# A change to a kernel

A Trainium2 kernel in Tile. Each change is traced through the code before it is run; then its result is given, and at the end why.

## The inputs

From the reference program:

~~~python
D_MODEL = 1024
BATCH = 1
SEQ = 2048
DEPTH = 1
HEAD_DIM = 64
D_MIX = D_MODEL
D_SB = D_MIX // 2
SB_HEADS = D_SB // HEAD_DIM
D_CONV = D_MIX // 4
CONV_GROUPS = D_CONV // HEAD_DIM
CONV_WIDTH = 3
D_POOL = D_MIX - D_SB - D_CONV
POOL_WINDOWS = (2, 4, 8, 16)
POOL_GROUPS = len(POOL_WINDOWS)
POOL_GROUP_DIM = D_POOL // POOL_GROUPS
D_IN = 3 * D_SB + 3 * D_CONV + D_POOL
SPLITS = (D_SB, 2 * D_SB, 3 * D_SB, 3 * D_SB + D_CONV, 3 * D_SB + 2 * D_CONV, 3 * D_SB + 3 * D_CONV)
D_FF = 4 * D_MODEL
Q_BLOCK = 128
DEEPNORM_ALPHA = (2 * DEPTH) ** 0.25
DEEPNORM_BETA = (8 * DEPTH) ** -0.25
LN_EPS = 1e-5
RMS_EPS = 1e-6
kernel_name = "hybrid_sb_attn_shortconv_pool_deepnorm"
_drawn_inputs = setup_inputs
def setup_inputs(seed: int = 0) -> dict:
    key = jax.random.key(seed)
    ks = jax.random.split(key, 16)
    f32 = jnp.float32
    x = jax.random.normal(ks[0], (BATCH, SEQ, D_MODEL), f32)
    w_in = jax.random.normal(ks[1], (DEPTH, D_MODEL, D_IN), f32) * D_MODEL ** -0.5
    conv_w = jax.random.normal(ks[2], (DEPTH, CONV_WIDTH, D_CONV), f32) * CONV_WIDTH ** -0.5
    pool_w = jax.random.normal(ks[3], (DEPTH, POOL_GROUPS, POOL_GROUP_DIM, POOL_GROUP_DIM), f32) * POOL_GROUP_DIM ** -0.5
    pool_scale = 1.0 + 0.1 * jax.random.normal(ks[4], (DEPTH, D_POOL), f32)
    mix_norm_g = 1.0 + 0.02 * jax.random.normal(ks[5], (DEPTH, D_MIX), f32)
    w_o = jax.random.normal(ks[6], (DEPTH, D_MIX, D_MODEL), f32) * (D_MIX ** -0.5) * DEEPNORM_BETA
    ln1_g = 1.0 + 0.02 * jax.random.normal(ks[7], (DEPTH, D_MODEL), f32)
    ln1_b = 0.02 * jax.random.normal(ks[8], (DEPTH, D_MODEL), f32)
    w_up = jax.random.normal(ks[9], (DEPTH, D_MODEL, D_FF), f32) * D_MODEL ** -0.5
    w_down = jax.random.normal(ks[10], (DEPTH, D_FF, D_MODEL), f32) * (D_FF ** -0.5) * DEEPNORM_BETA
    ln2_g = 1.0 + 0.02 * jax.random.normal(ks[11], (DEPTH, D_MODEL), f32)
    ln2_b = 0.02 * jax.random.normal(ks[12], (DEPTH, D_MODEL), f32)
    return {"x": x, "w_in": w_in, "conv_w": conv_w, "pool_w": pool_w,
            "pool_scale": pool_scale, "mix_norm_g": mix_norm_g, "w_o": w_o,
            "ln1_g": ln1_g, "ln1_b": ln1_b, "w_up": w_up, "w_down": w_down,
            "ln2_g": ln2_g, "ln2_b": ln2_b}
def setup_inputs(seed=0):
    import zlib
    import numpy as np
    out = dict(_drawn_inputs(seed))
    spreads = {}
    factors = {'mix_norm_g': 5.837, 'ln1_g': 2.741, 'ln1_b': 2.841, 'ln2_g': 2.829, 'ln2_b': 2.887}
    for name, (base, spread) in spreads.items():
        noise = np.random.default_rng([zlib.crc32(name.encode()), seed]).standard_normal(out[name].shape)
        drawn = base * np.exp(spread * noise) if base else spread * noise
        out[name] = __import__('jax').numpy.asarray(drawn.astype(out[name].dtype))
    for name, factor in factors.items():
        out[name] = (out[name] * factor).astype(out[name].dtype)
    return out
~~~

## The kernel

This version passes the check below.

~~~python
from contextlib import ExitStack
import heapq
import numpy as np
import concourse.bass as bass
import concourse.tile as tile
from concourse import mybir
from concourse.masks import make_identity
F = mybir.dt.float32
R = mybir.dt.float32r
AF = mybir.ActivationFunctionType
ALU = mybir.AluOpType
ENG = mybir.EngineType
PSUM = bass.MemoryType.PSUM
DRAM = bass.MemoryType.DRAM
P = 128
S = 2048
D = 1024
DFF = 4096
CH = 512
NC = S // CH
HEADS = 8
HD = 64
ND = D // P
HALF = 1024
NT = HALF // P
ALPHA = 2.0 ** 0.25
LN_EPS = 1e-5
RMS_EPS = 1e-6
WINDOWS = (2, 4, 8, 16)
MM = 0.22
FILL = (8, 8, 7, 7)
class Pace:
    def __init__(self):
        self.now, self.seq, self.heap = 0.0, 0, []
    def after(self, delay, fn):
        heapq.heappush(self.heap, (self.now + delay, self.seq, fn))
        self.seq += 1
    def step(self, dt):
        self.now += dt
        while self.heap and self.heap[0][0] <= self.now:
            heapq.heappop(self.heap)[2]()
    def flush(self):
        while self.heap:
            self.step(0.2)
class Kernel:
    def __init__(self, nc, tc, A, out):
        self.nc, self.tc, self.A, self.out = nc, tc, A, out
        self.pace = Pace()
        self.done = set()
        self.extra_busy = False
    def build(self):
        nc, tc = self.nc, self.tc
        with ExitStack() as ctx:
            const = ctx.enter_context(tc.tile_pool(name="const", bufs=1))
            dram = ctx.enter_context(tc.tile_pool(name="dram", bufs=1, space=DRAM))
            nc.scalar.preload_act_table_set("natural_log_exp_and_others")
            self.ident = const.tile([P, P], F, name="ident")
            make_identity(nc, self.ident)
            self.eps_ln = const.tile([P, 1], F, name="eps_ln")
            nc.vector.memset(self.eps_ln, LN_EPS)
            self.eps_rms = const.tile([P, 1], F, name="eps_rms")
            nc.vector.memset(self.eps_rms, RMS_EPS)
            def scratch(shape, name, n):
                return [[dram.tile(shape, F, name=f"{name}{c}_{i}") for i in range(n)] for c in range(NC)]
            self.qscr = scratch([2, HD, CH], "qscr", HEADS)
            self.kscr = scratch([2, HD, CH], "kscr", HEADS)
            self.vscr = scratch([4, P, 4, P], "vscr", 2)
            self.mscr = scratch([P, CH], "mscr", ND)
            self.x1scr = scratch([P, D], "x1scr", 4)
            self.tscr = scratch([P, 4, ND, P], "tscr", 2)
            with ExitStack() as c1:
                self.mixers(c1)
            with ExitStack() as c2:
                self.feed_forward(c2)
    def hi(self, dst, src, scale=None):
        if scale is None:
            self.nc.scalar.copy(dst, src)
        else:
            self.nc.scalar.activation(dst, src, AF.Identity, scale=scale)
    def lo(self, dst, src, hi, scale=None, eng=None):
        eng = eng or self.nc.vector
        if scale is None:
            eng.tensor_tensor(dst, src, hi.bitcast(F), ALU.subtract)
        else:
            eng.scalar_tensor_tensor(dst, src, scale, hi.bitcast(F), ALU.mult, ALU.subtract)
    def rsqrt(self, pool, var, eps, eps_t, shape, tag):
        nc = self.nc
        y = pool.tile(shape, F, name=f"{tag}y", tag=f"{tag}y", bufs=1)
        t = pool.tile(shape, F, name=f"{tag}t", tag=f"{tag}t", bufs=1)
        def first():
            nc.scalar.activation(y, var, AF.Ln, bias=eps_t)
            nc.scalar.activation(y, y, AF.Exp, scale=-0.5)
            nc.scalar.activation(t, y, AF.Square)
        def second():
            nc.vector.scalar_tensor_tensor(t, var, eps, t, ALU.add, ALU.mult)
            nc.vector.tensor_scalar(t, t, -0.5, 1.5, ALU.mult, ALU.add)
        return y, t, first, second
    def bcast(self, pool, name):
        t = pool.tile([P, D], F, name=name)
        self.nc.sync.dma_start(t, self.A[name].partition_broadcast(P))
        return t
    def layer_norm(self, pool, t, g, b, eng, then=None):
        nc = self.nc
        st = pool.tile([P, 2, 6], F, name="st", tag="st", bufs=2)
        mv = pool.tile([P, 2], F, name="mv", tag="mv", bufs=2)
        y, n, first, second = self.rsqrt(pool, mv[:, 1:2], LN_EPS, self.eps_ln, [P, 1], "ln")
        def stats():
            for i in range(2):
                nc.vector.bn_stats(st[:, i, :], t[:, i * 512:(i + 1) * 512])
            nc.vector.bn_aggr(mv, st)
        def apply():
            second()
            nc.vector.tensor_tensor(y, y, n, ALU.mult)
            nc.vector.tensor_scalar(t, t, mv[:, 0:1], y, ALU.subtract, ALU.mult)
            eng.tensor_tensor(t, t, g, ALU.mult)
            eng.tensor_tensor(t, t, b, ALU.add)
            if then:
                then()
        if then is None:
            stats()
            first()
            apply()
        else:
            stats()
            self.pace.after(1.5, first)
            self.pace.after(3.0, apply)
    def extra(self, fn):
        if self.extra_busy:
            self.pace.after(0.4, lambda: self.extra(fn))
            return
        self.extra_busy = True
        def free():
            self.extra_busy = False
        fn(self.ppd.tile([P, CH], F, name="dn", tag="dn", bufs=2), free)
    def mm(self, out, lhsT, rhs, start, stop):
        self.nc.tensor.matmul(out, lhsT, rhs, start=start, stop=stop)
    def mixers(self, ctx):
        nc, tc, A = self.nc, self.tc, self.A
        self.pa = p = ctx.enter_context(tc.tile_pool(name="att", bufs=1, reuse_waits="tile"))
        self.ppa = ctx.enter_context(tc.tile_pool(name="attps", bufs=1, space=PSUM, reuse_waits="tile"))
        self.ppd = ctx.enter_context(tc.tile_pool(name="denseps", bufs=1, space=PSUM, reuse_waits="tile"))
        self.blk = p.tile([P, P], F, name="blk")
        nc.vector.memset(self.blk, 0.0)
        nc.vector.memset(self.blk[0:HD, 0:HD], 1.0 / HD)
        nc.vector.memset(self.blk[HD:P, HD:P], 1.0 / HD)
        self.gain = p.tile([P, ND], F, name="gain")
        nc.sync.dma_start(self.gain, A["mix_g"])
        with tc.manual_schedule(engines={ENG.PE, ENG.Activation, ENG.DVE, ENG.Pool}):
            fill = self.dense()
            def pull(n):
                for _ in range(n):
                    if next(fill, None) is None:
                        self.pace.step(MM)
            def need(keys):
                tries = 0
                while not all(k in self.done for k in keys):
                    pull(1)
                    tries += 1
                    assert tries < 100000
            for n in self.attention(need):
                pull(n)
            for worked in fill:
                if not worked:
                    self.pace.step(MM)
            self.pace.flush()
    def rms(self, m, j, c, pool, who):
        nc, pace = self.nc, self.pace
        sq = pool.tile([P, CH], F, name=f"sq{who}")
        def square():
            nc.gpsimd.tensor_tensor(sq, m, m, ALU.mult)
            pace.after(2.5, lambda: self.extra(product))
        def product(ps, free):
            self.mm(ps, self.blk, sq, True, True)
            y, t, first, second = self.rsqrt(pool, ps, RMS_EPS, self.eps_rms, [P, CH], f"rms{who[0]}")
            def rest():
                second()
                free()
                nc.vector.scalar_tensor_tensor(y, m, self.gain[:, j:j + 1], y, ALU.mult, ALU.mult)
                nc.vector.tensor_tensor(y, y, t, ALU.mult)
                nc.sync.dma_start(self.mscr[c][j], y)
                self.done.add(("mix", c, j))
            pace.after(0.9, first)
            pace.after(2.7, rest)
        square()
    def dense(self):
        nc, tc, A, pace = self.nc, self.tc, self.A, self.pace
        with ExitStack() as ctx:
            pd = ctx.enter_context(tc.tile_pool(name="dense", bufs=1, reuse_waits="tile"))
            cw = pd.tile([P, 2, 3], F, name="cw")
            nc.sync.dma_start(cw, A["conv_w"])
            psc = pd.tile([P, 2], F, name="psc")
            nc.sync.dma_start(psc, A["pool_scale"])
            rcount = pd.tile([P, 2, 16], F, name="rcount")
            nc.sync.dma_start(rcount, A["rcount"])
            pw = []
            for i in range(2):
                w = pd.tile([P, P], F, name=f"pw{i}")
                nc.vector.memset(w, 0.0)
                nc.sync.dma_start(w[0:HD, 0:HD], A["pool_w"][2 * i])
                nc.sync.dma_start(w[HD:P, HD:P], A["pool_w"][2 * i + 1])
                pw.append(w)
            ucar = pd.tile([P, 2, 2], F, name="ucar")
            nc.vector.memset(ucar, 0.0)
            pcar = pd.tile([P, 2, 15], F, name="pcar")
            nc.vector.memset(pcar, 0.0)
            self.d = dict(pd=pd, cw=cw, psc=psc, rcount=rcount, pw=pw, ucar=ucar, pcar=pcar)
            groups = []
            for cs in ((0, 1), (2, 3)):
                for g in range(2):
                    groups += [("k", 2 + g, cs), ("q", g, cs), ("v", 4 + g, cs)]
            for c in range(NC):
                groups += [("c", 7, (c,)), ("h", 8, (c,)), ("b", 6, (c,)), ("p", 9, (c,))]
            loads = [0, 1, 2, 3, 0, 1, 2, 3]
            last = {}
            seq = []
            for gi, (kind, _, cs) in enumerate(groups):
                for c in cs:
                    lx = c if kind in "kqv" else 4 + c
                    last[lx] = (gi, c)
                    seq.append(lx)
            weights, xs = {}, {}
            def load_w(gi, urgent=False):
                src = A["w_in"][groups[gi][1]]
                hi, lo = [], []
                for half in range(2):
                    raw = pd.tile([P, 4, 256], F, name="wraw", tag="wraw", bufs=2)
                    nc.sync.dma_start(raw, src[half])
                    h = pd.tile([P, 4, 256], R, name="wh", tag="wh", bufs=4)
                    l = pd.tile([P, 4, 256], R, name="wl", tag="wl", bufs=4)
                    def split_hi(h=h, raw=raw):
                        self.hi(h, raw)
                    def split_lo(h=h, l=l, raw=raw, half2=0):
                        s = slice(2 * half2, 2 * half2 + 2)
                        self.lo(l[:, s], raw[:, s], h[:, s], eng=nc.gpsimd)
                    if urgent:
                        split_hi()
                        split_lo()
                        split_lo(half2=1)
                    else:
                        t0 = 3.5 + 4.0 * half
                        pace.after(t0, split_hi)
                        pace.after(t0 + 0.8, split_lo)
                        pace.after(t0 + 2.0, lambda f=split_lo: f(half2=1))
                    hi.append(h)
                    lo.append(l)
                weights[gi] = (hi, lo)
            def load_x(lx, urgent=False):
                c = loads[lx]
                xh, xl = [], []
                for d in range(ND):
                    raw = pd.tile([P, CH], F, name="xraw", tag="xraw", bufs=2)
                    nc.sync.dma_start(raw, A["xt"][c, d])
                    h = pd.tile([P, CH], R, name="xh", tag="xh", bufs=2 * ND)
                    l = pd.tile([P, CH], R, name="xl", tag="xl", bufs=2 * ND)
                    if urgent:
                        self.hi(h, raw)
                        self.lo(l, raw, h)
                    else:
                        t0 = 2.5 + 1.3 * d
                        pace.after(t0, lambda h=h, raw=raw: self.hi(h, raw))
                        pace.after(t0 + 0.7, lambda h=h, l=l, raw=raw: self.lo(l, raw, h, eng=nc.gpsimd))
                    xh.append(h)
                    xl.append(l)
                xs[lx] = (xh, xl)
            load_w(0, True)
            load_x(0, True)
            load_w(1)
            load_x(1)
            for gi, (kind, g, cs) in enumerate(groups):
                if gi not in weights:
                    load_w(gi)
                hi, lo = weights.pop(gi)
                for ci, c in enumerate(cs):
                    if ci == len(cs) - 1 and gi + 1 < len(groups) and gi + 1 not in weights:
                        load_w(gi + 1)
                    lx = c if kind in "kqv" else 4 + c
                    xh, xl = xs[lx]
                    for e in range(2):
                        ps = self.ppd.tile([P, CH], F, name="dn", tag="dn", bufs=2)
                        if kind == "v":
                            pv = ps.rearrange("p (j e) -> p j e", j=2)
                            for j in range(2):
                                ts = slice((2 * e + j) * P, (2 * e + j + 1) * P)
                                for d in range(ND):
                                    wh, wl = hi[d // 4][:, d % 4, :], lo[d // 4][:, d % 4, :]
                                    yield self.tick(pv[:, j, :], xh[d][:, ts], wh, d == 0, False, 0.5)
                                    yield self.tick(pv[:, j, :], xh[d][:, ts], wl, False, False, 0.5)
                                    yield self.tick(pv[:, j, :], xl[d][:, ts], wh, False, d == ND - 1, 0.5)
                        else:
                            es = slice(e * P, (e + 1) * P)
                            for d in range(ND):
                                wh, wl = hi[d // 4][:, d % 4, es], lo[d // 4][:, d % 4, es]
                                yield self.tick(ps, wh, xh[d], d == 0, False)
                                yield self.tick(ps, wh, xl[d], False, False)
                                yield self.tick(ps, wl, xh[d], False, d == ND - 1)
                        self.evacuate(kind, g, c, e, ps)
                    if last[lx] == (gi, c) and lx + 2 < len(loads):
                        load_x(lx + 2)
            while len([k for k in self.done if k[0] == "mix" and k[2] >= 4]) < 16:
                yield None
        with ExitStack() as ctx:
            pe = ctx.enter_context(tc.tile_pool(name="oproj", bufs=1, reuse_waits="tile"))
            yield from self.project_out(pe)
            while pace.heap:
                yield None
    def tick(self, out, lhsT, rhs, start, stop, cost=1.0):
        self.mm(out, lhsT, rhs, start, stop)
        self.pace.step(MM * cost)
        return True
    def evacuate(self, kind, g, c, e, ps):
        nc, pace, d = self.nc, self.pace, self.d
        pd = d["pd"]
        if kind == "v":
            vst = pd.tile([P, 2, 4, P], R, name="vst", tag="vst", bufs=1)
            pv = ps.rearrange("p (j h x) -> p j h x", j=2, h=4)
            vh, vl = vst[:, :, :, 0:HD], vst[:, :, :, HD:P]
            def low():
                self.lo(vl, pv, vh)
                for j in range(2):
                    nc.sync.dma_start(self.vscr[c][g - 4][:, :, 2 * e + j, :].rearrange("h p x -> p h x"),
                                      vst.bitcast(F)[:, j])
                if e == 1:
                    self.done.add(("v", c, g - 4))
            pace.after(0.3, lambda: self.hi(vh, pv))
            pace.after(1.1, low)
        elif kind in "qk":
            scr, scale = (self.qscr, -0.125) if kind == "q" else (self.kscr, None)
            h = pd.tile([P, CH], R, name="qh", tag="qh", bufs=1)
            l = pd.tile([P, CH], R, name="ql", tag="ql", bufs=1)
            pair = 2 * (g % 2) + e
            def low():
                self.lo(l, ps, h, scale)
                for hh in range(2):
                    t = scr[c][2 * pair + hh]
                    rows = slice(hh * HD, (hh + 1) * HD)
                    nc.sync.dma_start(t[0], h.bitcast(F)[rows])
                    nc.sync.dma_start(t[1], l.bitcast(F)[rows])
                self.done.add((kind, c, pair))
            pace.after(0.3, lambda: self.hi(h, ps, scale))
            pace.after(1.1, low)
        elif kind == "c":
            t = pd.tile([P, CH], F, name=f"cs{e}")
            d[f"cs{e}"] = t
            pace.after(0.3, lambda: nc.scalar.copy(t, ps))
        elif kind == "h":
            u = pd.tile([P, CH + 15], F, name="u", tag="pa", bufs=1)
            y, cw, ucar = d[f"cs{e}"], d["cw"], d["ucar"]
            def conv():
                nc.vector.tensor_copy(u[:, 0:2], ucar[:, e, :])
                nc.vector.tensor_tensor(u[:, 2:CH + 2], ps, y, ALU.mult)
                nc.vector.tensor_copy(ucar[:, e, :], u[:, CH:CH + 2])
                nc.vector.tensor_scalar(y, u[:, 0:CH], cw[:, e, 0:1], None, ALU.mult)
                nc.vector.scalar_tensor_tensor(y, u[:, 1:CH + 1], cw[:, e, 1:2], y, ALU.mult, ALU.add)
                nc.vector.scalar_tensor_tensor(y, u[:, 2:CH + 2], cw[:, e, 2:3], y, ALU.mult, ALU.add)
            pace.after(0.3, conv)
        elif kind == "b":
            y = d[f"cs{e}"]
            def gate():
                nc.vector.tensor_tensor(y, ps, y, ALU.mult)
                pace.after(1.2, lambda: self.rms(y, 4 + e, c, pd, f"b{e}"))
            pace.after(0.3, gate)
        else:
            self.pool_mixer(c, e, ps)
    def pool_mixer(self, c, i, ps):
        nc, pace, d = self.nc, self.pace, self.d
        pd, pcar, rcount = d["pd"], d["pcar"], d["rcount"]
        W = CH + 15
        a = pd.tile([P, W], F, name="pa", tag="pa", bufs=1)
        s1 = pd.tile([P, W], F, name="pb", tag="pb", bufs=1)
        s2 = pd.tile([P, W], F, name="pc", tag="pc", bufs=1)
        pl = pd.tile([P, CH], F, name=f"pl{i}")
        def evac():
            nc.vector.tensor_copy(a[:, 0:15], pcar[:, i, :])
            nc.scalar.copy(a[:, 15:W], ps)
        def sums():
            nc.vector.tensor_copy(pcar[:, i, :], a[:, CH:W])
            nc.gpsimd.tensor_tensor(s1[:, 1:W], a[:, 1:W], a[:, 0:W - 1], ALU.add)
            if i == 0:
                nc.gpsimd.tensor_tensor(s2[HD:P, 3:W], s1[HD:P, 3:W], s1[HD:P, 1:W - 2], ALU.add)
            else:
                nc.gpsimd.tensor_tensor(s2[:, 3:W], s1[:, 3:W], s1[:, 1:W - 2], ALU.add)
                nc.gpsimd.tensor_tensor(s1[:, 7:W], s2[:, 7:W], s2[:, 3:W - 4], ALU.add)
                nc.gpsimd.tensor_tensor(s2[HD:P, 15:W], s1[HD:P, 15:W], s1[HD:P, 7:W - 8], ALU.add)
        def pooled():
            k = 16 if c == 0 else 0
            for half, (s, w) in enumerate(((s1, WINDOWS[2 * i]), (s2, WINDOWS[2 * i + 1]))):
                r = slice(half * HD, (half + 1) * HD)
                if k:
                    nc.vector.tensor_tensor(pl[r, 0:k], s[r, 15:15 + k], rcount[r, i, :], ALU.mult)
                    nc.vector.tensor_tensor(pl[r, 0:k], pl[r, 0:k], a[r, 15:15 + k], ALU.subtract)
                nc.vector.scalar_tensor_tensor(pl[r, k:], s[r, 15 + k:W], 1.0 / w, a[r, 15 + k:W],
                                               ALU.mult, ALU.subtract)
        def product(po, free):
            self.mm(po, d["pw"][i], pl, True, True)
            def scaled():
                nc.scalar.activation(pl, po, AF.Identity, scale=d["psc"][:, i:i + 1])
                free()
            pace.after(0.9, scaled)
            pace.after(2.0, lambda: self.rms(pl, 6 + i, c, pd, f"b{i}"))
        wait = 5.5 if i else 3.0
        pace.after(0.3, evac)
        pace.after(1.0, sums)
        pace.after(1.0 + wait, pooled)
        pace.after(3.0 + wait, lambda: self.extra(product))
    def project_out(self, pe):
        nc, A, pace = self.nc, self.A, self.pace
        g1, b1 = self.bcast(pe, "ln1_g"), self.bcast(pe, "ln1_b")
        wo = ([], [])
        def load_mix(c):
            mh, ml = [], []
            for e in range(ND):
                raw = pe.tile([P, CH], F, name="mraw", tag="mraw", bufs=2)
                nc.sync.dma_start(raw, self.mscr[c][e])
                h = pe.tile([P, CH], R, name="mh", tag="mh", bufs=ND)
                l = pe.tile([P, CH], R, name="ml", tag="ml", bufs=ND)
                t0 = 3.0 + 1.3 * e
                pace.after(t0, lambda h=h, raw=raw: self.hi(h, raw))
                pace.after(t0 + 0.7, lambda h=h, l=l, raw=raw: self.lo(l, raw, h, eng=nc.gpsimd))
                mh.append(h)
                ml.append(l)
            return mh, ml
        for e in range(ND):
            raw = pe.tile([P, D], F, name="woraw", tag="woraw", bufs=2)
            nc.sync.dma_start(raw, A["w_o"][e])
            h = pe.tile([P, D], R, name=f"woh{e}")
            l = pe.tile([P, D], R, name=f"wol{e}")
            t0 = 6.0 + 3.0 * e
            pace.after(t0, lambda h=h, raw=raw: self.hi(h, raw))
            for i in range(2):
                s = slice(512 * i, 512 * (i + 1))
                pace.after(t0 + 1.0 + 1.3 * i,
                           lambda h=h, l=l, raw=raw, s=s: self.lo(l[:, s], raw[:, s], h[:, s], eng=nc.gpsimd))
            wo[0].append(h)
            wo[1].append(l)
        hold = 31.0
        for c in range(NC):
            while not all(("mix", c, j) in self.done for j in range(ND)):
                yield None
            mh, ml = load_mix(c)
            wait = pace.now + max(hold, 15.0)
            hold = 0.0
            while pace.now < wait:
                yield None
            for t in range(4):
                r = pe.tile([P, D], F, name="r", tag="r", bufs=3)
                row = c * CH + t * P
                nc.sync.dma_start(r, A["x"][row:row + P, :])
                ts = slice(t * P, (t + 1) * P)
                for dd in range(2):
                    gs = slice(dd * 512, (dd + 1) * 512)
                    ps = self.ppd.tile([P, CH], F, name="dn", tag="dn", bufs=2)
                    for e in range(ND):
                        wh, wl = wo[0][e][:, gs], wo[1][e][:, gs]
                        yield self.tick(ps, mh[e][:, ts], wh, e == 0, False)
                        yield self.tick(ps, mh[e][:, ts], wl, False, False)
                        yield self.tick(ps, ml[e][:, ts], wh, False, e == ND - 1)
                    pace.after(0.3, lambda r=r, gs=gs, ps=ps: nc.vector.scalar_tensor_tensor(
                        r[:, gs], r[:, gs], ALPHA, ps, ALU.mult, ALU.add))
                def finish(c=c, t=t, r=r):
                    nc.sync.dma_start(self.x1scr[c][t], r)
                    for dd in range(2):
                        pace.after(3.0, lambda dd=dd: self.transposed(c, t, r, pe, dd))
                pace.after(1.2, lambda r=r, finish=finish: self.layer_norm(pe, r, g1, b1, nc.vector, finish))
    def transposed(self, c, t, r, pe, dd):
        nc, pace = self.nc, self.pace
        th = pe.tile([P, 4, P], R, name="x1h", tag="x1h", bufs=2)
        tl = pe.tile([P, 4, P], R, name="x1l", tag="x1l", bufs=2)
        ds = slice(4 * dd, 4 * dd + 4)
        def turn(ps, free):
            tp = ps.rearrange("p (i t) -> p i t", i=4)
            for i in range(4):
                d = 4 * dd + i
                nc.tensor.transpose(out=tp[:, i, :], in_=r[:, d * P:(d + 1) * P], identity=self.ident)
            def low():
                self.lo(tl, tp, th)
                nc.sync.dma_start(self.tscr[c][0][:, t, ds, :], th.bitcast(F))
                nc.sync.dma_start(self.tscr[c][1][:, t, ds, :], tl.bitcast(F))
                free()
            pace.after(0.3, lambda: self.hi(th, tp))
            pace.after(1.0, low)
        self.extra(turn)
    def attention(self, need):
        nc, pace, p, pp = self.nc, self.pace, self.pa, self.ppa
        macros = [(c, h, sg) for c in range(NC) for h in range(HEADS) for sg in range(c, -1, -1)]
        units = [(m, j) for m in range(len(macros)) for j in range(4)]
        M = {}
        heads = {}
        def prep(m):
            if m >= len(macros):
                return
            c, h, sg = macros[m]
            need([("q", c, h // 2), ("k", sg, h // 2), ("v", sg, h // 4)])
            if (c, h) not in heads:
                q = p.tile([P, 2, CH], F, name="q", tag="q", bufs=2)
                src = self.qscr[c][h].rearrange("a r t -> r a t")
                nc.sync.dma_start(q[0:HD], src)
                nc.sync.dma_start(q[HD:P], src)
                heads[c, h] = dict(q=q.bitcast(R), carry=[None] * 4)
            k = p.tile([P, CH], F, name="k", tag="k", bufs=2)
            nc.sync.dma_start(k, self.kscr[sg][h].rearrange("a r t -> (a r) t"))
            v = p.tile([P, 4, P], F, name="v", tag="v", bufs=2)
            nc.sync.dma_start(v, self.vscr[sg][h // 4][h % 4])
            M[m] = dict(k=k.bitcast(R), v=v.bitcast(R), head=heads[c, h], diag=sg == c, sg=sg, c=c, h=h, g=[])
        def scores(u):
            if u >= len(units):
                return
            m, j = units[u]
            mm = M[m]
            w = (j + 1) * P if mm["diag"] else CH
            z = pp.tile([P, CH], F, name="z", tag="z", bufs=3)
            q = mm["head"]["q"]
            for b in range(2):
                self.mm(z[:, 0:w], q[:, b, j * P:(j + 1) * P], mm["k"][:, 0:w], b == 0, b == 1)
            mm[j] = dict(z=z, w=w)
        def select(t, cols, sign):
            nc.gpsimd.affine_select(t[:, cols], t[:, cols], pattern=[[-sign, P]], compare_op=ALU.is_gt,
                                    fill=0.0, base=0, channel_multiplier=sign)
        def soft(u):
            if u >= len(units):
                return
            m, j = units[u]
            mm, x = M[m], M[m][j]
            z, w = x["z"], x["w"]
            e = x["e"] = p.tile([P, CH], F, name="e", tag="e", bufs=3)
            nc.scalar.activation(e[:, 0:w], z[:, 0:w], AF.Abs)
            if mm["diag"]:
                ds = slice(j * P, (j + 1) * P)
                x["z"] = p.tile([P, CH], F, name="zc", tag="zc", bufs=2)
                nc.scalar.copy(x["z"][:, 0:w], z[:, 0:w])
                select(x["z"], ds, 1)
            nc.scalar.activation(e[:, 0:w], e[:, 0:w], AF.Exp, scale=-1.0)
            nc.scalar.activation(e[:, 0:w], e[:, 0:w], AF.Ln, bias=1.0)
            if mm["diag"]:
                select(e, ds, 1)
        def scan(u):
            if u < 0 or u >= len(units):
                return
            m, j = units[u]
            mm, x = M[m], M[m][j]
            z, w, e, hd = x["z"], x["w"], x["e"], mm["head"]
            nc.vector.scalar_tensor_tensor(e[:, 0:w], z[:, 0:w], 0.0, e[:, 0:w], ALU.max, ALU.add)
            g = p.tile([P, CH], F, name="g", tag="g", bufs=8)
            if mm["diag"]:
                nc.vector.tensor_copy(g[:, w - 1:w], e[:, w - 1:w])
            else:
                nc.vector.tensor_tensor(g[:, w - 1:w], e[:, w - 1:w], hd["carry"][j], ALU.add)
            nc.vector.tensor_tensor_scan(g[:, w - 2::-1], e[:, w - 2::-1], z[:, w - 1:0:-1], g[:, w - 1:w],
                                         ALU.add, ALU.subtract)
            if mm["sg"]:
                cr = hd["carry"][j] = p.tile([P, 1], F, name=f"carry{j}", bufs=2)
                nc.vector.tensor_tensor(cr, g[:, 0:1], z[:, 0:1], ALU.subtract)
            mm["g"].append(g)
        def block_of(s):
            m, b = divmod(s - 5, 4)
            return (m, b) if s >= 5 and m < len(macros) else None
        def turn(s):
            at = block_of(s)
            if at is None:
                return
            m, b = at
            mm = M[m]
            tp = pp.tile([P, CH], F, name="tp", tag="tp", bufs=1)
            for j in range(b if mm["diag"] else 0, 4):
                nc.tensor.transpose(out=tp[:, j * P:(j + 1) * P], in_=mm["g"][j][:, b * P:(b + 1) * P],
                                    identity=self.ident)
            mm["tp", b] = tp
        def weights(s):
            at = block_of(s)
            if at is None:
                return
            m, b = at
            mm = M[m]
            t0 = b * P if mm["diag"] else 0
            a = p.tile([P, CH], F, name="at", tag="at", bufs=2)
            nc.scalar.activation(a[:, t0:], mm["tp", b][:, t0:], AF.Exp, scale=-1.0)
            if mm["diag"]:
                select(a, slice(t0, t0 + P), -1)
            mm["at", b] = a
        def halves(s):
            at = block_of(s)
            if at is None:
                return
            m, b = at
            mm = M[m]
            t0 = b * P if mm["diag"] else 0
            th = p.tile([P, CH], R, name="th", tag="th", bufs=2)
            tl = p.tile([P, CH], R, name="tl", tag="tl", bufs=2)
            a = mm["at", b]
            nc.vector.tensor_copy(th[:, t0:], a[:, t0:])
            self.lo(tl[:, t0:], a[:, t0:], th[:, t0:])
            mm["t", b] = (th, tl)
        def values(s):
            at = block_of(s)
            if at is None:
                return
            m, b = at
            mm = M[m]
            hd = mm["head"]
            t0 = b * P if mm["diag"] else 0
            if mm["diag"] and b == 0:
                hd["o"] = pp.tile([P, CH], F, name="o", tag="o", bufs=2)
            th, tl = mm["t", b]
            end = mm["sg"] == 0 and b == 3
            self.mm(hd["o"][:, t0:], mm["v"][:, b, :], th[:, t0:], mm["diag"] and b == 0, False)
            self.mm(hd["o"][:, t0:], mm["v"][:, b, :], tl[:, t0:], False, end)
            if end:
                finish(mm)
        def finish(mm):
            c, h, o = mm["c"], mm["h"], mm["head"]["o"]
            if h % 2 == 0:
                M["mix"] = p.tile([P, CH], F, name="mixr", tag="mixr", bufs=2)
            mix = M["mix"]
            own = slice((h % 2) * HD, (h % 2) * HD + HD)
            other = slice(HD - own.start, P - own.start)
            pace.after(0.3, lambda: nc.scalar.copy(mix[own], o[other]))
            pace.after(2.0, lambda: nc.vector.tensor_tensor(mix[own], o[own], mix[own], ALU.add))
            if h % 2:
                pace.after(3.5, lambda: self.rms(mix, h // 2, c, p, "a"))
        prep(0)
        scores(0)
        for s in range(len(units) + 8):
            u = s
            if s % 4 == 0:
                prep(s // 4 + 1)
            n = FILL[macros[min(s // 4, len(macros) - 1)][0]]
            soft(u)
            scan(u - 1)
            scores(u + 1)
            turn(s)
            yield n // 2
            values(s - 2)
            weights(s)
            halves(s - 1)
            yield n - n // 2
            pace.step(0.8)
    def feed_forward(self, ctx):
        nc, tc, A = self.nc, self.tc, self.A
        p = ctx.enter_context(tc.tile_pool(name="ff", bufs=1, reuse_waits="tile"))
        pp = ctx.enter_context(tc.tile_pool(name="ffps", bufs=1, space=PSUM, reuse_waits="tile"))
        FG = 2
        g2, b2 = self.bcast(p, "ln2_g"), self.bcast(p, "ln2_b")
        for half in range(2):
            xh, xl = [], []
            for th in range(2):
                c = 2 * half + th
                for i, dst in enumerate((xh, xl)):
                    t = p.tile([P, 4, ND, P], F, name=f"x1{i}{th}")
                    nc.sync.dma_start(t, self.tscr[c][i])
                    dst.append(t.bitcast(R))
            y = [p.tile([P, D], F, name=f"y{t}") for t in range(NT)]
            for g in range(DFF // (P * FG)):
                hid = []
                for fi in range(FG):
                    f = g * FG + fi
                    raw = p.tile([P, ND, P], F, name="uraw", tag="wraw", bufs=2)
                    nc.sync.dma_start(raw, A["w_up"][f])
                    wh = p.tile([P, ND, P], R, name="uh", tag="uh", bufs=2)
                    wl = p.tile([P, ND, P], R, name="ul", tag="ul", bufs=2)
                    self.hi(wh, raw)
                    self.lo(wl, raw, wh, eng=nc.gpsimd)
                    hh = p.tile([P, HALF], R, name="hh", tag="hh", bufs=3)
                    hl = p.tile([P, HALF], R, name="hl", tag="hl", bufs=3)
                    for th in range(2):
                        ts = slice(th * 512, (th + 1) * 512)
                        ps = pp.tile([P, 512], F, name="up", tag="up", bufs=3)
                        for d in range(ND):
                            self.mm(ps, wh[:, d, :], xh[th][:, :, d, :], d == 0, False)
                            self.mm(ps, wh[:, d, :], xl[th][:, :, d, :], False, False)
                            self.mm(ps, wl[:, d, :], xh[th][:, :, d, :], False, d == ND - 1)
                        rl = p.tile([P, 512], F, name="rl", tag="rl", bufs=2)
                        nc.scalar.activation(rl, ps, AF.Relu)
                        nc.scalar.activation(hh[:, ts], rl, AF.Square)
                        nc.vector.scalar_tensor_tensor(rl, ps, 0.0, rl, ALU.max, ALU.mult)
                        self.lo(hl[:, ts], rl, hh[:, ts])
                    draw = p.tile([P, D], F, name="draw", tag="wraw", bufs=2)
                    nc.sync.dma_start(draw, A["w_down"][f * P:(f + 1) * P, :])
                    dh = p.tile([P, D], R, name="dh", tag="dh", bufs=3)
                    dl = p.tile([P, D], R, name="dl", tag="dl", bufs=3)
                    self.hi(dh, draw)
                    self.lo(dl, draw, dh, eng=nc.gpsimd)
                    hid.append((hh, hl, dh, dl))
                for t in range(NT):
                    ts = slice(t * P, (t + 1) * P)
                    for dd in range(2):
                        ds = slice(dd * 512, (dd + 1) * 512)
                        ps = pp.tile([P, 512], F, name="dn", tag="dn", bufs=3)
                        for fi, (hh, hl, dh, dl) in enumerate(hid):
                            self.mm(ps, hh[:, ts], dh[:, ds], fi == 0, False)
                            self.mm(ps, hh[:, ts], dl[:, ds], False, False)
                            self.mm(ps, hl[:, ts], dh[:, ds], False, fi == FG - 1)
                        if g == 0:
                            nc.vector.tensor_copy(y[t][:, ds], ps)
                        else:
                            nc.vector.tensor_tensor(y[t][:, ds], ps, y[t][:, ds], ALU.add)
            for t in range(NT):
                o = p.tile([P, D], F, name="o", tag="o", bufs=2)
                nc.sync.dma_start(o, self.x1scr[2 * half + t // 4][t % 4])
                nc.vector.scalar_tensor_tensor(o, o, ALPHA, y[t], ALU.mult, ALU.add)
                self.layer_norm(p, o, g2, b2, nc.gpsimd)
                row = half * HALF + t * P
                nc.sync.dma_start(self.out[row:row + P, :], o)
def kernel(**inputs):
    import concourse.bacc as bacc
    from concourse.bass_utils import run_bass_kernel_spmd
    a = {k: np.asarray(v) for k, v in inputs.items()}
    x = a["x"][0]
    con = np.ascontiguousarray
    pos = np.arange(16)
    rc = np.zeros((P, 2, 16), np.float32)
    for g, w in enumerate(WINDOWS):
        rc[(g % 2) * HD:(g % 2 + 1) * HD, g // 2, :] = 1.0 / np.minimum(pos + 1, w)
    arrays = {
        "x": con(x),
        "xt": con(x.reshape(NC, CH, ND, P).transpose(0, 2, 3, 1)),
        "w_in": con(a["w_in"][0].reshape(2, 4, P, 10, 256).transpose(3, 0, 2, 1, 4)),
        "w_o": con(a["w_o"][0].reshape(ND, P, D)),
        "w_up": con(a["w_up"][0].reshape(ND, P, DFF // P, P).transpose(2, 1, 0, 3)),
        "w_down": con(a["w_down"][0]),
        "conv_w": con(a["conv_w"][0].reshape(3, 2, P).transpose(2, 1, 0)),
        "pool_w": con(a["pool_w"][0]),
        "pool_scale": con(a["pool_scale"][0].reshape(2, P).T),
        "mix_g": con(a["mix_norm_g"][0].reshape(ND, P).T),
        "rcount": rc,
        "ln1_g": con(a["ln1_g"][0]),
        "ln1_b": con(a["ln1_b"][0]),
        "ln2_g": con(a["ln2_g"][0]),
        "ln2_b": con(a["ln2_b"][0]),
    }
    nc = bacc.Bacc("TRN2", target_bir_lowering=False, num_devices=1)
    aps = {k: nc.dram_tensor(f"in_{k}", v.shape, F, kind="ExternalInput").ap() for k, v in arrays.items()}
    out = nc.dram_tensor("out", (S, D), F, kind="ExternalOutput").ap()
    with tile.TileContext(nc) as tc:
        Kernel(nc, tc, aps, out).build()
    r = run_bass_kernel_spmd(nc, [{f"in_{k}": v for k, v in arrays.items()}], core_ids=[0])
    return r.results[0]["out"].reshape(1, S, D)
~~~

## The check

Each version is built for the chip and then run in the instruction-level simulator with its race detector on. The run must end, and the outputs must be finite and agree with the reference within bounds. A version can fail by a data race, a semaphore race, a deadlock, NaN or inf, wrong values, a read of memory that it has not written, or a refusal by the build. The simulator fills memory that was never written with NaN and refuses most reads of bytes that still belong to an earlier tile. Tile gives a tile its slot at its first write; tiles of one tag take their slots in the order in which the code first writes them, while other ready work may be reordered; a deadlock over slots is found when the kernel is built.

## Change 1, to the kernel above

~~~diff
--- before.py
+++ after.py
@@ -507,7 +507,7 @@
             m, j = units[u]
             mm = M[m]
             w = (j + 1) * P if mm["diag"] else CH
-            z = pp.tile([P, CH], F, name="z", tag="z", bufs=3)
+            z = pp.tile([P, CH], F, name="z", tag="z", bufs=4)
             q = mm["head"]["q"]
             for b in range(2):
                 self.mm(z[:, 0:w], q[:, b, j * P:(j + 1) * P], mm["k"][:, 0:w], b == 0, b == 1)
@@ -515,41 +515,65 @@
         def select(t, cols, sign):
             nc.gpsimd.affine_select(t[:, cols], t[:, cols], pattern=[[-sign, P]], compare_op=ALU.is_gt,
                                     fill=0.0, base=0, channel_multiplier=sign)
-        def soft(u):
+        def unit(u):
+            m, j = units[u]
+            return M[m], M[m][j], j
+        def soft_abs(u):
             if u >= len(units):
                 return
-            m, j = units[u]
-            mm, x = M[m], M[m][j]
+            mm, x, j = unit(u)
             z, w = x["z"], x["w"]
             e = x["e"] = p.tile([P, CH], F, name="e", tag="e", bufs=3)
             nc.scalar.activation(e[:, 0:w], z[:, 0:w], AF.Abs)
             if mm["diag"]:
-                ds = slice(j * P, (j + 1) * P)
                 x["z"] = p.tile([P, CH], F, name="zc", tag="zc", bufs=2)
                 nc.scalar.copy(x["z"][:, 0:w], z[:, 0:w])
-                select(x["z"], ds, 1)
+                select(x["z"], slice(j * P, (j + 1) * P), 1)
+        def soft_exp(u):
+            if u >= len(units):
+                return
+            mm, x, j = unit(u)
+            e, w = x["e"], x["w"]
             nc.scalar.activation(e[:, 0:w], e[:, 0:w], AF.Exp, scale=-1.0)
+        def soft_ln(u):
+            if u >= len(units):
+                return
+            mm, x, j = unit(u)
+            e, w = x["e"], x["w"]
             nc.scalar.activation(e[:, 0:w], e[:, 0:w], AF.Ln, bias=1.0)
             if mm["diag"]:
-                select(e, ds, 1)
-        def scan(u):
+                select(e, slice(j * P, (j + 1) * P), 1)
+        def add_max(u):
             if u < 0 or u >= len(units):
                 return
-            m, j = units[u]
-            mm, x = M[m], M[m][j]
-            z, w, e, hd = x["z"], x["w"], x["e"], mm["head"]
+            mm, x, j = unit(u)
+            z, w, e = x["z"], x["w"], x["e"]
             nc.vector.scalar_tensor_tensor(e[:, 0:w], z[:, 0:w], 0.0, e[:, 0:w], ALU.max, ALU.add)
-            g = p.tile([P, CH], F, name="g", tag="g", bufs=8)
+        def scan_head(u):
+            if u < 0 or u >= len(units):
+                return
+            mm, x, j = unit(u)
+            w, e = x["w"], x["e"]
+            g = x["g"] = p.tile([P, CH], F, name="g", tag="g", bufs=8)
             if mm["diag"]:
                 nc.vector.tensor_copy(g[:, w - 1:w], e[:, w - 1:w])
             else:
-                nc.vector.tensor_tensor(g[:, w - 1:w], e[:, w - 1:w], hd["carry"][j], ALU.add)
+                nc.vector.tensor_tensor(g[:, w - 1:w], e[:, w - 1:w], mm["head"]["carry"][j], ALU.add)
+            mm["g"].append(g)
+        def scan(u):
+            if u < 0 or u >= len(units):
+                return
+            mm, x, j = unit(u)
+            z, w, e, g = x["z"], x["w"], x["e"], x["g"]
             nc.vector.tensor_tensor_scan(g[:, w - 2::-1], e[:, w - 2::-1], z[:, w - 1:0:-1], g[:, w - 1:w],
                                          ALU.add, ALU.subtract)
+        def carry(u):
+            if u < 0 or u >= len(units):
+                return
+            mm, x, j = unit(u)
             if mm["sg"]:
-                cr = hd["carry"][j] = p.tile([P, 1], F, name=f"carry{j}", bufs=2)
-                nc.vector.tensor_tensor(cr, g[:, 0:1], z[:, 0:1], ALU.subtract)
-            mm["g"].append(g)
+                cr = mm["head"]["carry"][j] = p.tile([P, 1], F, name=f"carry{j}", bufs=2)
+                nc.vector.tensor_tensor(cr, x["g"][:, 0:1], x["z"][:, 0:1], ALU.subtract)
         def block_of(s):
             m, b = divmod(s - 5, 4)
             return (m, b) if s >= 5 and m < len(macros) else None
@@ -576,7 +600,7 @@
             if mm["diag"]:
                 select(a, slice(t0, t0 + P), -1)
             mm["at", b] = a
-        def halves(s):
+        def halves_hi(s):
             at = block_of(s)
             if at is None:
                 return
@@ -587,8 +611,16 @@
             tl = p.tile([P, CH], R, name="tl", tag="tl", bufs=2)
             a = mm["at", b]
             nc.vector.tensor_copy(th[:, t0:], a[:, t0:])
-            self.lo(tl[:, t0:], a[:, t0:], th[:, t0:])
             mm["t", b] = (th, tl)
+        def halves_lo(s):
+            at = block_of(s)
+            if at is None:
+                return
+            m, b = at
+            mm = M[m]
+            t0 = b * P if mm["diag"] else 0
+            th, tl = mm["t", b]
+            self.lo(tl[:, t0:], mm["at", b][:, t0:], th[:, t0:])
         def values(s):
             at = block_of(s)
             if at is None:
@@ -598,7 +630,7 @@
             hd = mm["head"]
             t0 = b * P if mm["diag"] else 0
             if mm["diag"] and b == 0:
-                hd["o"] = pp.tile([P, CH], F, name="o", tag="o", bufs=2)
+                hd["o"] = pp.tile([P, CH], F, name="o", tag="o", bufs=1)
             th, tl = mm["t", b]
             end = mm["sg"] == 0 and b == 3
             self.mm(hd["o"][:, t0:], mm["v"][:, b, :], th[:, t0:], mm["diag"] and b == 0, False)
@@ -612,26 +644,34 @@
             mix = M["mix"]
             own = slice((h % 2) * HD, (h % 2) * HD + HD)
             other = slice(HD - own.start, P - own.start)
-            pace.after(0.3, lambda: nc.scalar.copy(mix[own], o[other]))
-            pace.after(2.0, lambda: nc.vector.tensor_tensor(mix[own], o[own], mix[own], ALU.add))
+            nc.scalar.copy(mix[own], o[other])
+            pace.after(0.3, lambda: nc.vector.tensor_tensor(mix[own], o[own], mix[own], ALU.add))
             if h % 2:
                 pace.after(3.5, lambda: self.rms(mix, h // 2, c, p, "a"))
         prep(0)
         scores(0)
-        for s in range(len(units) + 8):
-            u = s
+        scores(1)
+        soft_abs(0)
+        for s in range(len(units) + 9):
             if s % 4 == 0:
                 prep(s // 4 + 1)
             n = FILL[macros[min(s // 4, len(macros) - 1)][0]]
-            soft(u)
-            scan(u - 1)
-            scores(u + 1)
+            weights(s - 1)
+            soft_exp(s)
+            halves_hi(s - 2)
+            add_max(s - 1)
+            yield n // 2
+            scores(s + 2)
+            soft_abs(s + 1)
+            halves_lo(s - 2)
+            scan_head(s - 1)
+            yield n // 4
+            soft_ln(s)
+            carry(s - 2)
+            scan(s - 1)
             turn(s)
-            yield n // 2
-            values(s - 2)
-            weights(s)
-            halves(s - 1)
-            yield n - n // 2
+            values(s - 3)
+            yield n - n // 2 - n // 4
             pace.step(0.8)
     def feed_forward(self, ctx):
         nc, tc, A = self.nc, self.tc, self.A
@@ -693,7 +733,7 @@
                         else:
                             nc.vector.tensor_tensor(y[t][:, ds], ps, y[t][:, ds], ALU.add)
             for t in range(NT):
-                o = p.tile([P, D], F, name="o", tag="o", bufs=2)
+                o = p.tile([P, D], F, name="o", tag="o", bufs=1)
                 nc.sync.dma_start(o, self.x1scr[2 * half + t // 4][t % 4])
                 nc.vector.scalar_tensor_tensor(o, o, ALPHA, y[t], ALU.mult, ALU.add)
                 self.layer_norm(p, o, g2, b2, nc.gpsimd)
~~~

### Trace

1. The diff, hunk by hunk.
 - `scores`: PSUM tag "z" goes from 3 slots to 4.
 - `soft` splits into `soft_abs`, `soft_exp` and `soft_ln`. Tags "e" (3) and "zc" (2) keep their counts.
 - `scan` splits into `add_max`, `scan_head`, `scan` and `carry`. `g` is now kept in `x["g"]`.
 - `halves` splits into `halves_hi` and `halves_lo`.
 - PSUM tag "o" goes from 2 slots to 1.
 - `finish`: the ScalarE copy is issued at once and the add after 0.3.
 - Main loop: new order and offsets, `len(units) + 9` trips, prologue `scores(0)`, `scores(1)`, `soft_abs(0)`.
 - `feed_forward`: SBUF tag "o" goes from 2 slots to 1.

2. PSUM space. Each [128, 512] fp32 tile is 2048 bytes, one bank. z 4 + tp 1 + o 1 + dn 2 = 8 banks, all 8 that exist. The old sum was 3 + 1 + 2 + 2 = 8. It fits, and SBUF only shrinks.

3. Names and first trips. `scores(s + 2)` at s=0 uses unit 2 of macro 0, prepared by `prep(0)`. At s=2 it uses unit 4, macro 1, prepared at s=0. `x["e"]` comes from `soft_abs(s + 1)` one trip before `soft_exp`. `x["g"]` is set by `scan_head(s - 1)` before `scan(s - 1)` in the same trip. `carry(u)` runs at s=u+2, while `scan_head(u + 4)` reads it at s=u+5. Every name is set before its use.

4. Last trips. The last block of the last macro turns at s = 5 + 4(M-1) + 3 = len+4. Its `weights` runs at len+5, `halves` at len+6 and `values` at len+7. The range reaches len+8, so nothing is dropped.

5. Single "o" bank. A head ends in `values(s - 3)`, and the next head may write `o` at trip s+1. Does the read delayed by 0.3 come before that write? `pace.step(0.8)` ends the trip and pops everything due, so the `tensor_tensor` on `o[own]` is issued first. The ScalarE copy is issued inside `finish`. Both readers precede the new writer, and the add needs no later matmul. That closes it.

6. "tp", "at", "th", "tl", "e", "g".
 - `weights(s - 1)` reads tp before `turn(s)` rewrites it.
 - at(s-1) takes the slot of at(s-3), whose last reader `halves_lo` ran at s-1.
 - th(s-2) takes the slot of th(s-4), read by `values` at s-1.
 - e(s+1) takes the slot of e(s-2), read last by `scan(s - 2)` at s-1.
 - g(4m+8) is written at s=4m+9, after the last turn of macro m at 4m+8.

 None of these needs a release that is issued later.

7. "z" in PSUM, off the diagonal with sg > 0, for example (2, h, 1). `scores(s + 2)` takes the slot of z(s-2), whose last reader `carry(s - 2)` is issued later in the same trip. PE waits for DVE there. The DVE work ahead of that carry is `halves_hi(s - 2)`, `add_max(s - 1)`, `halves_lo(s - 2)` and `scan_head(s - 1)`, fed by ScalarE results issued earlier (`soft_ln(s - 1)` and `weights(s - 2)`, both one trip back). No cycle appears among the attention instructions. This alone is a stall.

8. "zc", two slots, written in `soft_abs` on diagonal units. The copy is `nc.scalar.copy(x["z"][:, 0:w], z[:, 0:w])`. For c=0, zc(s+1) takes the slot of zc(s-1), whose last reader is `scan(s - 1)`, issued after the copy in trip s. `add_max(s - 1)` needs `soft_ln(s - 1)`, issued at trip s-1 ahead of the copy. `carry` does nothing because `mm["sg"]` is 0. The attention chain gets through.

9. The same tag for c=1. The macros of c=0 are 0 to 7, units 0 to 31. Macro 8 is (1, 0, 1), units 32 to 35, with `diag` true and `sg` equal to 1. `carry` therefore runs and reads `x["z"][:, 0:1]`. For a diagonal unit `x["z"]` was replaced by zc, so zc(32) lives until `carry(32)`, issued at s=34.
 - s=31: `soft_abs(32)` writes zc(32).
 - s=32: `soft_abs(33)` writes zc(33). Both slots are now held.
 - s=33: `soft_abs(34)` must write zc(34) and needs the slot of zc(32), so it waits for `carry(32)`.

10. Can `carry(32)` run while that copy waits? The DVE order at s=34 is `halves_hi(32)`, `add_max(33)`, `halves_lo(32)`, `scan_head(33)`, then `carry(32)`. `add_max(33)` reads e(33) after `soft_ln(33)`. That Ln is on ScalarE at s=33, behind `soft_abs(34)` in the same trip. The ring is: copy zc(34) waits for `carry(32)`; `carry(32)` is behind `add_max(33)` on DVE; `add_max(33)` waits for `soft_ln(33)`; `soft_ln(33)` is behind copy zc(34) on ScalarE.

11. Could reordering break the ring? `tc.manual_schedule(engines={ENG.PE, ENG.Activation, ENG.DVE, ENG.Pool})` names both engines, so their queues keep the written order. The Trainium skill's PSUM page also gives ScalarE and VectorE strict FIFO queues. Could zc(33) free its slot instead? Its readers include `add_max(33)` itself, so it cannot. The old code issued `scan(u - 1)` with its carry before the next `soft`, so zc(u-2) had no reader left when zc(u) was written. The split moved `carry` one trip later and `soft_abs` one trip earlier while the tag stayed at 2 slots.

12. "v" and "k". v(m+1) takes the slot of v(m-1), read last by `values` at s=4m+7, while k(m+2) is needed by `scores(4m+8)` at s=4m+6. If the sync queue kept v(m+1) ahead of k(m+2), that would be a second ring. The sync engine is not in the manual set and its order is not shown, so this stays possible only.

13. Feed-forward "o" with one slot: the DMA load of the next row block waits for the output DMA of the previous one, issued earlier. That is only serial.

14. Weighing. The zc ring in steps 9 and 10 does not depend on timing and is met at unit 34, the first macro that is diagonal with sg > 0. It involves slots, so the build should find it before any value is computed. The possible ring of step 12 would give the same class. No race or wrong value was found ahead of it. The forecast is a deadlock over the two "zc" slots.

Verdict before the run: it deadlocks (chance of passing: 4 in 100).

### Result

The version deadlocked.

~~~text
DeadlockException: Deadlock detected!
Tile xraw_5586 (needed by I-5587, InstDMACopy from kernel.py::252) is waiting for a slot of tag 'xraw' (without tag= or offset=, a tile's tag is its name) of pool 'dense' (bufs=2); all of that tag's slots are held by xraw_5578, xraw_5582.
Tile q_3043 (needed by I-3044, InstDMACopy from kernel.py::496) is waiting for a slot of tag 'q' (without tag= or offset=, a tile's tag is its name) of pool 'att' (bufs=2); all of that tag's slots are held by q_2339, q_2697.
Tile v_2344 (needed by I-2345, InstDMACopy from kernel.py::502) is waiting for a slot of tag 'v' (without tag= or offset=, a tile's tag is its name) of pool 'att' (bufs=2); all of that tag's slots are held by v_1957, v_2155.
Tile k_2849 (needed by I-2850, InstDMACopy from kernel.py::500) is waiting for a slot of tag 'k' (without tag= or offset=, a tile's tag is its name) of pool 'att' (bufs=2); all of that tag's slots are held by k_2522, k_2700.
Tile zc_2581 (needed by I-2582, InstTensorCopy from kernel.py::530) is waiting for a slot of tag 'zc' (without tag= or offset=, a tile's tag is its name) of pool 'att' (bufs=2); all of that tag's slots are held by zc_2491, zc_2544.
Tile wraw_3610 (needed by I-3611, InstDMACopy from kernel.py::227) is waiting for a slot of tag 'wraw' (without tag= or offset=, a tile's tag is its name) of pool 'dense' (bufs=2); all of that tag's slots are held by wraw_2888, wraw_2892.
Tile tp_2638 (needed by I-2639, InstMatmult from kernel.py::588) is waiting for a slot of tag 'tp' (without tag= or offset=, a tile's tag is its name) of pool 'attps' (bufs=1); all of that tag's slots are held by tp_2592.
If the tiles on a line above must be live at the same time, raise bufs= for their tag or give some of them another tag.
  line 772, in kernel: with tile.TileContext(nc) as tc:
~~~

## Trying a fix

Steps 9 and 10 found this ring. zc_2581, written by the copy at kernel.py::530, is zc(34); its holders zc_2491 and zc_2544 are zc(32) and zc(33). tp_2592 waits for `weights(33)` behind that copy, so tp_2638 waits too. A third slot keeps the delayed `carry`.

~~~diff
--- before.py
+++ after.py
@@ -527,5 +527,5 @@
             nc.scalar.activation(e[:, 0:w], z[:, 0:w], AF.Abs)
             if mm["diag"]:
-                x["z"] = p.tile([P, CH], F, name="zc", tag="zc", bufs=2)
+                x["z"] = p.tile([P, CH], F, name="zc", tag="zc", bufs=3)
                 nc.scalar.copy(x["z"][:, 0:w], z[:, 0:w])
                 select(x["z"], slice(j * P, (j + 1) * P), 1)
~~~

With three slots zc(s+1) waits for `carry(s - 2)`, whose DVE predecessor `add_max(s - 1)` needs only `soft_ln(s - 1)`, issued before that copy. The slot adds 2048 bytes per partition: about 211840 against about 212,800, counting const, att and dense. k_2700 holds a slot while v_2344 waits, so step 12's ring did not form here. The remaining risks are the narrow space and a ring through `dn` and the immediate copy in `finish`, which the first deadlock could hide. Chance of passing: 82 in 100.

The patched version passed the check.

The patched version passed, so the third slot cures the fault for the check; it was not run on a chip. The run supports the space forecast by fitting, but does not confirm its exact total. "needs only `soft_ln(s - 1)`" is false: on diagonal units `add_max(s - 1)` also needs the `zc` copy and both Pool selects, all written earlier. Every stage stays where the change put it; the price is 2048 bytes per partition.

## Why change 1 failed

The deciding rule comes from the message and the code: a tile waits until a slot of its tag is released. On the engines that `tc.manual_schedule` names, nothing written behind the waiting write on its own engine may pass it, so neither the last reader nor the work queued ahead of that reader on its engine may need work written behind that write.

Before the change `scan(u - 1)`, with its carry, was written before the `zc` copy of the next diagonal unit but one, so two slots were enough.

On a chip. The build stops while the instructions are being ordered, so no program exists and nothing reaches a chip.

The trace in hindsight. The forecast of a deadlock was right, and steps 9 and 10 decided it.

Step 12 rested on an unseen sync order, as it said. The message bears on it: k loads numbered above the blocked v load already hold slots, so they were not kept behind it. The patched version keeps `values(s - 3)` and the same k and v loads, and it builds. The z wait of step 7 does not appear in the message; the patched version keeps `carry(s - 2)` behind `scores(s + 2)` and passes, which agrees with step 7 that this wait closes no ring.

To carry over. When a software pipeline under a manual schedule is split into stages, take each tag's last reader in its new trip, including readers that run only on some iterations (here `carry` when `mm["sg"]` is nonzero), and check that the write reusing the slot is not ahead, on its engine, of something that the reader, or the work queued ahead of the reader on its own engine, needs.
